# A change to a kernel

A Trainium2 kernel in raw Bass. Each change is traced through the code before it is run; then its result is given, and at the end why.

## The inputs

From the reference program:

~~~python
D_MODEL = 1024
BATCH = 1
SEQ = 512
DEPTH = 2
DEC_BATCH = 8
DEC_SEQ = 8
PAST_LEN = 4096
PAGE_SIZE = 128
N_META = 16
D_MIX = D_MODEL
D_A = D_MIX // 2
D_R = D_MIX - D_A
H_A = 4
DK = D_A // H_A
DV = D_A // H_A
CHUNK = 64
CONV_W = 4
NB_R = 8
BW_R = D_R // NB_R
C_RG = 8.0
D_FF = ((8 * D_MODEL // 3 + 127) // 128) * 128
D_IN = 4 * D_A + 2 * H_A + 2 * D_R
EPS = 1e-6
kernel_name = "hymba_deltanet_rglru_macaron_step"
_drawn_inputs = setup_inputs
def setup_inputs(seed: int = 0) -> dict:
    key = jax.random.key(seed)
    ks = iter(jax.random.split(key, 48))
    f32 = jnp.float32
    def nrm(shape, scale):
        return jax.random.normal(next(ks), shape, f32) * scale
    def gain(shape):
        return 1.0 + nrm(shape, 0.02)
    a_log = jnp.log(jax.random.uniform(next(ks), (DEPTH, H_A), f32, 1.0, 16.0))
    dtv = jnp.exp(jax.random.uniform(next(ks), (DEPTH, H_A), f32, math.log(1e-3), math.log(1e-1)))
    dt_bias = dtv + jnp.log(-jnp.expm1(-dtv))
    a_c = jax.random.uniform(next(ks), (DEPTH, D_R), f32, 0.9, 0.999)
    a_base = a_c ** (1.0 / C_RG)
    lru_lambda = jnp.log(a_base) - jnp.log1p(-a_base)
    return {
        'x_prompt': nrm((BATCH, SEQ, D_MODEL), 1.0),
        'x_sample': nrm((DEC_BATCH, DEC_SEQ, D_MODEL), 1.0),
        'state_delta': nrm((DEPTH, DEC_BATCH, H_A, DK, DV), 0.1),
        'state_delta_conv': nrm((DEPTH, DEC_BATCH, CONV_W - 1, 3 * D_A), 1.0),
        'state_lru': nrm((DEPTH, DEC_BATCH, D_R), 0.5),
        'state_lru_conv': nrm((DEPTH, DEC_BATCH, CONV_W - 1, D_R), 1.0),
        'meta_tokens': nrm((N_META, D_MODEL), 1.0),
        'norm_ffn1': gain((DEPTH, D_MODEL)),
        'w_ffn1_gate': nrm((DEPTH, D_MODEL, D_FF), D_MODEL ** -0.5),
        'w_ffn1_up': nrm((DEPTH, D_MODEL, D_FF), D_MODEL ** -0.5),
        'w_ffn1_down': nrm((DEPTH, D_FF, D_MODEL), D_FF ** -0.5),
        'norm_mix': gain((DEPTH, D_MODEL)),
        'w_in': nrm((DEPTH, D_MODEL, D_IN), D_MODEL ** -0.5),
        'conv_qkv': nrm((DEPTH, CONV_W, 3 * D_A), CONV_W ** -0.5),
        'a_log': a_log,
        'dt_bias': dt_bias,
        'norm_delta_out': gain((DEPTH, DV)),
        'conv_lru_w': nrm((DEPTH, CONV_W, D_R), CONV_W ** -0.5),
        'conv_lru_b': nrm((DEPTH, D_R), 0.01),
        'w_rgate': nrm((DEPTH, NB_R, BW_R, BW_R), BW_R ** -0.5),
        'b_rgate': nrm((DEPTH, D_R), 0.01),
        'w_igate': nrm((DEPTH, NB_R, BW_R, BW_R), BW_R ** -0.5),
        'b_igate': nrm((DEPTH, D_R), 0.01),
        'lru_lambda': lru_lambda,
        'w_out': nrm((DEPTH, D_MIX, D_MODEL), D_MIX ** -0.5),
        'norm_ffn2': gain((DEPTH, D_MODEL)),
        'w_ffn2_gate': nrm((DEPTH, D_MODEL, D_FF), D_MODEL ** -0.5),
        'w_ffn2_up': nrm((DEPTH, D_MODEL, D_FF), D_MODEL ** -0.5),
        'w_ffn2_down': nrm((DEPTH, D_FF, D_MODEL), D_FF ** -0.5),
        'norm_final': gain((D_MODEL,)),
    }
def setup_inputs(seed=0):
    import zlib
    import numpy as np
    out = dict(_drawn_inputs(seed))
    spreads = {}
    factors = {'norm_ffn1': 3.668,
     'norm_delta_out': 20.856,
     'b_rgate': 24.457,
     'b_igate': 8.0,
     'norm_ffn2': 5.239,
     'norm_final': 8.561}
    for name, (base, spread) in spreads.items():
        noise = np.random.default_rng([zlib.crc32(name.encode()), seed]).standard_normal(out[name].shape)
        drawn = base * np.exp(spread * noise) if base else spread * noise
        out[name] = __import__('jax').numpy.asarray(drawn.astype(out[name].dtype))
    for name, factor in factors.items():
        out[name] = (out[name] * factor).astype(out[name].dtype)
    return out
~~~

## The kernel

This version passes the check below. Parts that the changes do not touch are left out, as marked.

~~~python
from contextlib import ExitStack
import numpy as np
import concourse.bass as bass
from concourse import mybir
F32 = mybir.dt.float32
F32R = mybir.dt.float32r
ACT = mybir.ActivationFunctionType
ALU = mybir.AluOpType
P = 128
DEPTH, D, SEQ, N_META = 2, 1024, 512, 16
SEQS, SLEN = 8, 8
TP = N_META + SEQ
TS = SEQS * SLEN
T = TP + TS
HALF = T // 2
KT = D // P
FT = 22
FA, FB = 12, 10
H, DK, DR = 4, 128, 512
# ... lines 20 to 25 left out
CH = [TS, P, P, P, P, TP - 4 * P]
T0 = [TP, 0, P, 2 * P, 3 * P, 4 * P]
NCH = len(CH)
LEVELS = [[2, 4]] + [[2, 4, 8, 16, 32, 64]] * 4 + [[2, 4, 8]]
# ... lines 30 to 38 left out
U_MIX = 24
U_OUT = 8
U_LAYER = 2 * U_FFN + U_MIX + U_OUT
B_FFN = (0, U_FFN + U_MIX + U_OUT)
B_MIX = U_FFN
B_OUT = U_FFN + U_MIX
AB_LAYER, AB_FFN, AB_MIX, AB_OUT = 54, (0, 35), 19, 31
# ... lines 46 to 69 left out
def build(nc, I, O):
# ... lines 71 to 73 left out
    def sem(name):
        return ctx.enter_context(nc.semaphore(name))
    with ctx:
# ... lines 77 to 117 left out
        with ExitStack() as st:
# ... lines 119 to 122 left out
            em, attn0, nt, z_m, y0 = (sb(n, [P, H, P], F32, st) for n in ("em", "attn0", "nt", "z_m", "y0"))
# ... lines 124 to 129 left out
            after_r = sb("after_r", [P, 2, P], F32R, st)
            gr_hi, gr_lo = (sb(n, [P, H, P], F32R, st) for n in ("gr_hi", "gr_lo"))
# ... lines 132 to 141 left out
        pair = [ctx.enter_context(nc.psum_tensor(f"pair{n}", [P, 2, 512], F32)) for n in "ABCD"]
        PA0, PA1, PB0, PB1, PC0, PC1, PD0, PD1 = (pair[i // 2][:, i % 2, :] for i in range(8))
        w_loaded = [sem("w_loaded0"), sem("w_loaded1")]
        w_hi_done, w_lo_done, unit_done = (sem(n) for n in (
            "w_hi_done", "w_lo_done", "unit_done"))
        silu_done, prod_done, mid_hi_done, mid_done = (sem(n) for n in (
            "silu_done", "prod_done", "mid_hi_done", "mid_done"))
        h_hi_done, h_done, sq_hi_done, sq_done, ss_used = (sem(n) for n in (
# ... lines 150 to 157 stand in the diff
            "pad_done", "conv_step", "conv_done", "kqv_done"))
        wba_hi_done, wba_done, lg_done, lg_scaled, logit_done, kq_sq_done, kq_sum_done = (sem(n) for n in (
            "wba_hi_done", "wba_done", "lg_done", "lg_scaled", "logit_done", "kq_sq_done", "kq_sum_done"))
        tok_d, tok_a, gsum_done, gexp_done = (sem(n) for n in (
            "tok_d", "tok_a", "gsum_done", "gexp_done"))
        gelu_done, ri_done, lru_a, lru_d, silu_z_done = (sem(n) for n in (
            "gelu_done", "ri_done", "lru_a", "lru_d", "silu_z_done"))
        grhs_done, dt_done, em_done, emm_done, kq_done = (sem(n) for n in (
            "grhs_done", "dt_done", "em_done", "emm_done", "kq_done"))
        kt_done, vt_done, kdec_done, vscaled_done, nt_done, attn_done = (sem(n) for n in (
            "kt_done", "vt_done", "kdec_done", "vscaled_done", "nt_done", "attn_done"))
        y0_tmp, y0_done, z0_done, z_init, nz_done, p_done, zp_done, z_upd, zt_done, y_upd = (sem(n) for n in (
            "y0_tmp", "y0_done", "z0_done", "z_init", "nz_done", "p_done", "zp_done", "z_upd", "zt_done", "y_upd"))
        ks_done, qs_done, qs_scaled, r_done, zr_done, vnew_done, av_done, kv_done, s_done = (sem(n) for n in (
            "ks_done", "qs_done", "qs_scaled", "r_done", "zr_done", "vnew_done", "av_done", "kv_done", "s_done"))
        o_done, o_sq_done, o_step, o_rms_done, on_done, ot_done, og_done = (sem(n) for n in (
            "o_done", "o_sq_done", "o_step", "o_rms_done", "on_done", "ot_done", "og_done"))
        seg_done, kst_done, kstt_done, vseg_done, segkv_done, seg_s_done = (sem(n) for n in (
            "seg_done", "kst_done", "kstt_done", "vseg_done", "segkv_done", "seg_s_done"))
        oy_hi_done, oy_done = (sem(n) for n in (
            "oy_hi_done", "oy_done"))
        taken = [sem("taken" + n) for n in "ABCD"]
        block = ctx.enter_context(nc.Block())
        def lv(c, k):
            return sum(len(LEVELS[i]) for i in range(c)) + k
# ... lines 183 to 199 left out
        def head(t, n, m):
            return t[0:n, :, 0:m]
        def bank(b, n, m):
            return b[0:n, 0:H * m].rearrange("p (h m) -> p h m", h=H)
# ... lines 204 to 209 left out
                return e_gs[0:n, after * H:(after + 1) * H]
            if c == NCH - 1:
                return e_gt[0:n, after * H:(after + 1) * H]
            return e_g[0:n, after * 16 + (c - 1) * H:after * 16 + c * H]
        def seg_state(h, s):
            return (s0a if h < 2 else s0b)[:, h % 2, s, :]
        PARTS = ((P, slice(1, 5)), (CH[0], slice(0, 1)), (CH[5], slice(5, 6)))
# ... lines 217 to 223 stand in the diff
                    for s in range(2):
                        eng.wait_ge(w_lo_done, u + it * 2 + (s + 1))
                        eng.dma_start(w_raw[:, s, 0:n], src[at + it * 2 + s]).then_inc(w_loaded[s], 16)
            def ffn(l, f):
                u = l * U_LAYER + B_FFN[f]
                load(u, FA, I["wgu"], l * (4 * FT) + f * 2 * FT, KT * P)
                load(u + 2 * FA, KT // 2, I["wda"], l * (2 * KT) + f * KT, FA * P)
                load(u + (2 * FA + KT), FB, I["wgu"], l * (4 * FT) + (f * 2 * FT + 2 * FA), KT * P)
                load(u + (2 * FT + KT), KT // 2, I["wdb"], l * (2 * KT) + f * KT, FB * P)
            with eng.Fori(0, DEPTH) as l:
                ffn(l, 0)
                load(l * U_LAYER + B_MIX, U_MIX // 2, I["win"], l * U_MIX, KT * P)
                load(l * U_LAYER + B_OUT, U_OUT // 2, I["wout"], l * U_OUT, KT * P)
# ... lines 237 to 243 left out
        def _(eng):
            count = eng.alloc_register("awaited_count")
            def apart(sem, value):
                eng.reg_mov(count, value)
                eng.wait_ge(mask_loaded, 16)
                eng.wait_ge(sem, count)
            eng.dma_start(gain0[:, :], I["gain0"]).then_inc(gain_loaded, 16)
            eng.dma_start(mask[:, :, :], I["mask"]).then_inc(mask_loaded, 16)
            with eng.Fori(0, DEPTH) as l:
                eng.wait_ge(rstd_done, l * NORMS + 1)
                for dst, name in ((vec[:, :], "vec"), (w_ba[:, :], "wba"), (w_ri[:, :, :, :], "wri"),
                                  (conv_hist[:, :, :, :], "chist"), (lru_h0[:, :, :], "lru0")):
                    eng.dma_start(dst, I[name][l]).then_inc(small_loaded, 16)
                u = l * U_LAYER + B_MIX
                with eng.Fori(0, U_MIX // 2) as it:
# ... lines 259 to 263 left out
                eng.tensor_copy(after_r[:, 0, :], mask[:, M_GT, :])
                eng.tensor_copy(after_r[:, 1, :], mask[:, M_GTS, :])
                eng.wait_ge(tok_d, l * TOK_D + T_G)
                def spread(c):
                    n = CH[c]
                    if c:
                        eng.wait_ge(dt_done, l * NCH + c)
                    tri = bh(mask[0:n, M_TRIS if c == 0 else M_TRI, 0:n], H)
                    eng.tensor_tensor(head(gr_hi, n, n), tri, bc(g_hi[0:n, c, :].bitcast(F32), n), ALU.mult)
                    eng.tensor_tensor(head(gr_lo, n, n), tri, bc(g_lo[0:n, c, :], n), ALU.mult).then_inc(grhs_done, 1)
                spread(0)
                apart(lru_d, l * (4 * LRU_D) + 4 * LRU_D + 1)
                eng.dma_start(s0a[:, :, :, :], I["s0"][l * 2]).then_inc(s0a_loaded, 16)
                eng.dma_start(s0b, I["s0"][l * 2 + 1]).then_inc(s0b_loaded, 16)
                eng.dma_start(O["conv"][l], conv_new[:, :, :]).then_inc(states_out, 16)
                eng.dma_start(O["lru"][l], lru_new[:, :, :]).then_inc(states_out, 16)
                spread(1)
                spread(2)
                apart(seg_s_done, l * H + H)
                eng.dma_start(O["ds"][l * 2], s0a[:, :, :, :]).then_inc(states_out, 16)
                eng.dma_start(O["ds"][l * 2 + 1], s0b).then_inc(states_out, 16)
                for c in range(3, NCH):
                    spread(c)
                apart(s_done, l * NCH + NCH)
                eng.dma_start(O["dp"][l], s_p[:, :, :]).then_inc(states_out, 16)
        @block.scalar
        def _(eng):
# ... lines 291 to 305 left out
            def gate_up(u, ab, tg, n, prev):
                def gate(use, s):
                    eng.wait_ge(taken[s], use + 2)
# ... lines 309 to 326 left out
            def to_x(u, ab, n, norm, gain_col, prev):
                def evac(it, s):
                    if norm is not None:
                        m = it * 2 + s
                        eng.wait_ge(taken[s], ab + it + 2)
# ... lines 332 to 340 left out
            def ffn(l, f, prev):
                u, ab, tg = l * U_LAYER + B_FFN[f], l * AB_LAYER + AB_FFN[f], l * (2 * FT) + f * FT
# ... lines 343 to 345 left out
                eng.wait_ge(small_loaded, l * (16 * SMALL) + 16 * SMALL)
                return to_x(u + (2 * FT + KT), ab + (FT // 2 + 4), FB * P, l * NORMS + (1 + 2 * f), (V_NM, V_NN)[f], t)
            def mix(l, prev):
                u, ab = l * U_LAYER + B_MIX, l * AB_LAYER + AB_MIX
# ... lines 350 to 355 left out
                def evac_gate(c):
                    eng.wait_ge(taken[1], ab + (6 + c + 1) + 1)
                    eng.activation(y_s[:, c, :], y_s[:, c, :], ACT.Gelu_apprx_tanh).then_inc(gelu_done, 1)
                def evac_z(c):
                    eng.wait_ge(taken[c % 2], ab + (10 + c // 2 + 1) + 1)
                    eng.activation(z_s[:, c, :], z_s[:, c, :], ACT.Silu).then_inc(silu_z_done, 1)
# ... lines 362 to 367 left out
                def tok1():
                    n = l * TOK_D
                    eng.wait_ge(tok_d, n + T_ABS)
                    eng.activation(sp["e"][:, :], sp["abs"][:, :], ACT.Exp, scale=-1.0)
                    eng.activation(ea[:, :], vec[:, V_ALOG:V_ALOG + H], ACT.Exp)
                    eng.activation(tok["beta"][:, :, :], logit[:, :, 0:4], ACT.Sigmoid).then_inc(tok_a, 1)
                def tok2():
                    eng.wait_ge(gsum_done, l + 1)
                    eng.activation(e_g[:, :], PD0[:, 0:32], ACT.Exp)
                    eng.activation(e_gs[0:CH[0], :], PD0[0:CH[0], 32:40], ACT.Exp)
                    eng.activation(e_gt[0:CH[5], :], PD0[0:CH[5], 40:48], ACT.Exp)
                    eng.activation(e_last[:, :], PD0[:, 48:48 + SUM_G], ACT.Exp).then_inc(gexp_done, 1)
# ... lines 380 to 390 stand in the diff
                def lru_2(c):
                    eng.wait_ge(lru_d, ld + (c * LRU_D + 3) + 1)
                    eng.activation(lt[:, 0, :], lt[:, 3, :], ACT.Sqrt).then_inc(lru_a, 1)
                def turn(it, first):
                    for s in range(2):
                        split(u + it * 2 + s, s, KT * P)
                        prev(s) if first else evac_kqv(it * 2 - 3 + s)
                turn(0, True)
                root(l * NORMS + 1)
                w_ba_high()
                split(u + 2, 0, KT * P)
                split(u + 3, 1, KT * P)
                evac_kqv(0)
                with eng.Fori(2, 6) as it:
                    turn(it, False)
# ... lines 406 to 411 stand in the diff
                        if n % 2:
                            evac_gate((n - 14) // 2)
                    else:
                        evac_z(n - 22)
                    if n == 14:
                        squares()
                    if n == 15:
# ... lines 419 to 433 stand in the diff
                    if c < NCH:
# ... lines 435 to 450 stand in the diff
                eng.activation(packed(z_c, n, LEVELS[c][0]), lower(bank(PC0, n, n), LEVELS[c][0]), ACT.Copy)
                eng.activation(head(z_m, n, n), bank(PC0, n, n), ACT.Copy).then_inc(z_init, 1)
            def new_y(l, c, k):
                n = CH[c]
                for g in range(2):
                    hs = slice(2 * g, 2 * g + 2)
                    eng.wait_ge(zt_done, at(l, c, k, g))
                    eng.activation(y_c[c % 2][0:n, hs, 0:n], bank((PD0, PD1)[g], n, n)[:, hs], ACT.Copy).then_inc(y_upd, 1)
            def scale_qs(l, c):
                n = CH[c]
                if c == 0:
                    for h in range(H):
# ... lines 463 to 465 left out
                        eng.activation(ks_t[:, h % 2, :, :], (PB0, PB1)[h % 2][:, 0:2 * n].rearrange("p (k t) -> p k t", k=2), ACT.Copy).then_inc(kst_done, 1)
# ... lines 467 to 472 left out
            def o_squares(l, c):
                n = CH[c]
                eng.wait_ge(o_done, l * NCH + c + 1)
                for h in range(H):
                    ins = eng.activation(qs[0:n, h, :], o_s[0:n, h, :], ACT.Square, accum_out=o_ss[0:n, h:h + 1])
                ins.then_inc(o_sq_done, 1)
            def o_root(l, c):
                n = CH[c]
# ... lines 481 to 489 stand in the diff
                t = ffn(l, 0, lambda s: None)
                mix(l, t)
                t = to_x(l * U_LAYER + B_OUT, l * AB_LAYER + AB_OUT, KT * P, l * NORMS + 2, V_N2, lambda s: None)
                t(0)
                t(1)
                root(l * NORMS + 2)
                eng.wait_ge(states_out, l * (16 * 5) + 16 * 5)
# ... lines 497 to 501 left out
        def _(eng):
# ... lines 503 to 516 left out
            def gate_up(u, ab, cd, tg, n, prev):
                def gate(v, s):
                    eng.wait_ge(unit_done, v + 3)
                    eng.tensor_tensor(tiles(gate_s[:, s, :]), cols(s), tiles(rstd[:, :]), ALU.mult).then_inc(taken[s], 1)
                def up(v, use, t, k, s):
                    eng.wait_ge(unit_done, v + 3)
                    eng.tensor_tensor(tiles(up_s[:, :]), cols(2 + s), tiles(rstd[:, :]), ALU.mult).then_inc(taken[2 + s], 1)
                    eng.wait_ge(taken[2 + s], use + 2)
# ... lines 525 to 542 left out
            def to_x(u, ab, n, weight, norm, gain_col, prev):
                def evac(it, s):
                    m = it * 2 + s
                    eng.wait_ge(unit_done, u + m + 3)
                    eng.scalar_tensor_tensor(tiles(x[:, m, :]), cols(s), weight, tiles(x[:, m, :]), ALU.mult, ALU.add).then_inc(taken[s], 1)
                    if norm is not None:
                        eng.wait_ge(taken[s], ab + it + 2)
# ... lines 550 to 558 left out
            def ffn(l, f, prev):
                u, ab, cd, tg = l * U_LAYER + B_FFN[f], l * AB_LAYER + AB_FFN[f], l * CD_LAYER + CD_FFN[f], l * (2 * FT) + f * FT
# ... lines 561 to 563 left out
                eng.wait_ge(taken[1], ab + (FA // 2 + 4) + 1)
                eng.wait_ge(small_loaded, l * (16 * SMALL) + 16 * SMALL)
                return to_x(u + (2 * FT + KT), ab + (FT // 2 + 4), FB * P, 0.5, l * NORMS + (1 + 2 * f), (V_NM, V_NN)[f], t)
            def mix(l, prev):
                u, ab = l * U_LAYER + B_MIX, l * AB_LAYER + AB_MIX
                la, ld = l * (4 * LRU_A), l * (4 * LRU_D)
                def evac_conv(s, m, use, j, out=None):
# ... lines 571 to 574 left out
                    eng.tensor_tensor(samples(cp[:, s, :], 3, SLEN),
                                      pair[s][:, 1, TP - HALF:HALF].rearrange("p (b t) -> p b t", b=SEQS),
                                      seq(rstd[:, TP:T]), ALU.mult).then_inc(taken[s], 1)
                    eng.wait_ge(taken[s], use + 2)
# ... lines 579 to 582 left out
                    if out is None:
# ... lines 584 to 593 left out
                    if out is None:
# ... lines 595 to 599 left out
                def scaled(s, m, dst):
                    eng.wait_ge(unit_done, u + m + 3)
                    eng.tensor_tensor(tiles(dst), cols(s), tiles(rstd[:, :]), ALU.mult).then_inc(taken[s], 1)
# ... lines 603 to 656 left out
                def lru_1(c):
                    n = [ld + c * LRU_D]
                    eng.wait_ge(lru_a, la + (c * LRU_A + 4))
                    eng.tensor_tensor(lt[:, 2, :], lt[:, 2, :], xc(c), ALU.mult).then_inc(lru_d, 1)
                    eng.tensor_tensor(lt[:, 0, :], lt[:, 1, :], lt[:, 1, :], ALU.mult).then_inc(lru_d, 1)
                    eng.wait_ge(lru_d, n[0] + 3)
                    eng.scalar_tensor_tensor(lt[:, 3, :], lt[:, 0, :], 1.0, lt[:, 3, :], ALU.add, ALU.mult).then_inc(lru_d, 1)
                def lru_2(c):
                    base = ld + c * LRU_D
                    start = lambda i: seq(lt[:, i, TP:T])[:, :, 0]
                    eng.wait_ge(lru_a, la + (c * LRU_A + 5))
                    eng.tensor_tensor(lt[:, 2, :], lt[:, 2, :], lt[:, 0, :], ALU.mult).then_inc(lru_d, 1)
                    eng.tensor_tensor(h_start[:, :], start(1), lru_h0[:, c, :], ALU.mult).then_inc(lru_d, 1)
                    eng.wait_ge(lru_d, base + 6)
                    eng.tensor_tensor(start(2), start(2), h_start[:, :], ALU.add).then_inc(lru_d, 1)
                    eng.memset(start(1), 0.0).then_inc(lru_d, 1)
                    eng.wait_ge(lru_d, base + 8)
                    eng.tensor_tensor_scan(lt[:, 3, :], lt[:, 1, :], lt[:, 2, :], 0.0, ALU.mult, ALU.add).then_inc(lru_d, 1)
                    eng.wait_ge(lru_d, base + 9)
                    eng.tensor_copy(lru_new[:, c, 0:1], lt[:, 3, TP - 1:TP]).then_inc(lru_d, 1)
                    eng.tensor_copy(lru_new[:, c, 1:9], seq(lt[:, 3, TP:T])[:, :, SLEN - 1]).then_inc(lru_d, 1)
                    eng.wait_ge(gelu_done, l * 4 + (c + 1))
                    eng.tensor_tensor(y_s[:, c, :], y_s[:, c, :], lt[:, 3, :], ALU.mult).then_inc(lru_d, 1)
# ... lines 680 to 690 left out
                for m in range(12, U_MIX):
# ... lines 692 to 700 left out
                    else:
                        if m == 20:
                            eng.wait_ge(kq_sum_done, l + 1)
                        scaled(m % 2, m, z_s[:, m - 20, :])
                    if m == 12:
                        tok1a()
                    if m == 13:
# ... lines 708 to 721 stand in the diff
                    if new:
                        scale_v(l, c)
                    if old:
                        new_v(l, c - 1)
                    level(l, c, 0)
                    if old:
                        update(l, c - 1)
# ... lines 729 to 740 stand in the diff
                    eng.wait_ge(oy_hi_done, l * KT + (j + 1))
                    eng.tensor_tensor(mid_lo[:, j, :], kqv[:, 8 + j, :] if j < 4 else y_s[:, j - 4, :],
                                      mid_hi[:, j, :].bitcast(F32), ALU.subtract).then_inc(oy_done, 1)
            def tk(name, c):
                return tok[name][0:CH[c], c, :]
            def decays(l, c):
                n, lc = CH[c], l * NCH + c
                tri = bh(mask[0:n, M_TRIS if c == 0 else M_TRI, 0:n], H)
                eng.wait_ge(em_done, lc + 1)
                eng.tensor_tensor(head(em, n, n), head(em, n, n), tri, ALU.mult).then_inc(emm_done, 1)
            def start(l, c):
                n, lc, y = CH[c], l * NCH + c, y_c[c % 2]
                eng.wait_ge(emm_done, lc + 1)
                eng.wait_ge(kq_done, lc + 1)
                for h in range(H):
                    ins = eng.scalar_tensor_tensor(nt[0:n, h, 0:n], PC0[0:n, h * n:(h + 1) * n], tok["bk2"][0:n, c, h:h + 1],
                                                   em[0:n, h, 0:n], ALU.mult, ALU.mult)
                ins.then_inc(nt_done, 1)
                eng.wait_ge(nt_done, lc + 1)
                eng.tensor_tensor(head(y, n, n), head(nt, n, n), bh(mask[0:n, M_L1T, 0:n], H), ALU.mult).then_inc(y0_tmp, 1)
                eng.wait_ge(y0_tmp, lc + 1)
                eng.tensor_tensor(head(y, n, n), bh(mask[0:n, M_ID, 0:n], H), head(y, n, n), ALU.subtract).then_inc(y0_done, 1)
                eng.tensor_tensor(head(attn[c % 2], n, n), bank(PC1, n, n), head(em, n, n), ALU.mult).then_inc(attn_done, 1)
                eng.wait_ge(kt_done, lc + 1)
                eng.tensor_tensor(kdec[c % 2][0:n, :, :], bank(PD1, n, P), bc(tok_e(c, n, 1), P), ALU.mult).then_inc(kdec_done, 1)
            def scale_v(l, c):
                n, lc = CH[c], l * NCH + c
                eng.wait_ge(vt_done, lc + 1)
                eng.tensor_tensor(vn_s[c % 2][0:n, :, :], bank(PD0, n, P), bc(tk("nk", c), P), ALU.mult).then_inc(vscaled_done, 1)
            def level(l, c, k):
                if c == NCH or k >= len(LEVELS[c]):
                    return
                n, s = CH[c], LEVELS[c][k]
# ... lines 774 to 779 left out
                for g in range(2):
# ... lines 781 to 786 left out
                    z = lower(head(z_m, n, n), s)[:, hs]
                    eng.tensor_tensor(z, z, packed((PC0, PC1)[g], n, s)[:, hs], ALU.subtract).then_inc(z_upd, 1)
            def residual(l, c):
                n, lc = CH[c], l * NCH + c
# ... lines 791 to 794 left out
                eng.wait_ge(vscaled_done, lc + 1)
# ... lines 796 to 799 left out
            def new_v(l, c):
                n, lc = CH[c], l * NCH + c
                eng.wait_ge(zr_done, lc + 1)
                eng.tensor_tensor(v_new[0:n, :, :], bank(PB0, n, P), bc(tk("nb", c), P), ALU.mult).then_inc(vnew_done, 1)
            def update(l, c):
                n, lc = CH[c], l * NCH + c
                if c:
                    eng.wait_ge(kv_done, l * (NCH - 1) + c)
                    for h in range(H):
                        at = (c - 1) * H + h
                        ins = eng.scalar_tensor_tensor(s_p[:, h, :], s_p[:, h, :], e_last[:, at:at + 1],
                                                       PB1[:, h * P:(h + 1) * P], ALU.mult, ALU.add)
                    ins.then_inc(s_done, 1)
                    eng.wait_ge(s_done, l * NCH + (c + 1))
                eng.wait_ge(av_done, lc + 1)
                eng.wait_ge(qs_scaled, lc + 1)
                eng.tensor_tensor(o_s[0:n, :, :], qs[0:n, :, :], bank(PA0, n, P), ALU.add).then_inc(o_done, 1)
                if c == 0:
                    eng.wait_ge(vnew_done, lc + 1)
                    segments(l, 0)
            def o_mean(l, c):
                n = CH[c]
# ... lines 822 to 825 left out
            def o_norm(l, c):
                n, lc, st = CH[c], l * NCH + c, l * (3 * NCH) + 3 * c
                eng.wait_ge(o_rms_done, lc + 1)
# ... lines 829 to 835 left out
            def o_gate(l, c):
                n, t0 = CH[c], T0[c]
                eng.wait_ge(ot_done, l * NCH + c + 1)
                eng.scalar_tensor_tensor(kqv[:, 8:12, t0:t0 + n], bank(PA1, P, n), vec[:, V_ON:V_ON + 1],
# ... lines 840 to 842 left out
            def segments(l, h):
                n, i = CH[0], l * H + (h + 1)
                eng.tensor_tensor(vseg[0:n, :, :], bh(v_new[0:n, h, :], SEGS), bc(mask[0:n, M_GTS, IND], P), ALU.mult).then_inc(vseg_done, 1)
                eng.wait_ge(segkv_done, i)
                for s in range(SEGS):
                    at = (NCH - 1) * H + s * H + h
                    ins = eng.scalar_tensor_tensor(seg_state(h, s), seg_state(h, s), e_last[:, at:at + 1],
                                                   (PB0, PB1)[s // 4][:, (s % 4) * P:(s % 4 + 1) * P], ALU.mult, ALU.add)
                ins.then_inc(seg_s_done, 1)
            for t in taken:
                eng.sem_inc(t, 1)
            eng.sem_inc(lru_d, 1)
            eng.memset(eps[:, 0:1], EPS)
            eng.memset(eps[:, 1:2], EPS * DK)
            eng.memset(logit[:, :, :], 0.0)
# ... lines 858 to 866 stand in the diff
                t = ffn(l, 0, lambda s: None)
                mix(l, t)
                t = to_x(l * U_LAYER + B_OUT, l * AB_LAYER + AB_OUT, KT * P, 1.0, l * NORMS + 2, V_N2, lambda s: None)
                t(0)
                t(1)
                root(l * NORMS + 2)
                eng.wait_ge(states_out, l * (16 * 5) + 16 * 5)
# ... lines 874 to 880 left out
        def _(eng):
            def product(pr, s, nk, hi, lo, u, each=None):
                eng.wait_ge(w_lo_done, u + 3)
                for k in range(nk):
# ... lines 885 to 887 left out
                    for a, b in ((w_hi, hi), (w_hi, lo), (w_lo, hi)):
                        for half in range(2):
                            ins = eng.matmul(pair[pr][:, half, 0:HALF], a[:, s, w], b[:, k, half * HALF:(half + 1) * HALF],
                                             start=k == 0 and b is hi and a is w_hi, stop=k == nk - 1 and a is w_lo)
                ins.then_inc(unit_done, 1)
            def squares(s, nsq, first=False, last=False):
                eng.wait_ge(sq_done, nsq + 1)
                for part in (sq_hi, sq_lo):
                    for half in range(2):
                        ins = eng.matmul(pair[3][:, half, 0:HALF], ones_r[:, :], part[:, s, half * HALF:(half + 1) * HALF],
                                         start=first and part is sq_hi, stop=last and part is sq_lo)
                ins.then_inc(ss_used, 1)
            def gate_up(u, ab, cd, n, norm=None):
                def turn(it, first):
                    v = u + it * 4
                    for s in range(2):
                        eng.wait_ge(taken[s], ab + it + 1)
                        product(s, 0, KT, h_hi, h_lo, v + 2 * s, (lambda k: eng.wait_ge(h_done, norm * KT + (k + 1))) if first and s == 0 and norm is not None else None)
                        if first and s == 1 and norm is not None:
                            eng.wait_ge(rms_done, norm + 1)
                        eng.wait_ge(taken[2 + s], cd + it + 1)
# ... lines 909 to 912 left out
            def to_x(u, ab, nk, norm, wait0):
                def turn(it, first):
                    for s in range(2):
                        eng.wait_ge(taken[s], ab + it + 1)
                        product(s, s, nk, mid_hi, mid_lo, u + it * 2 + s, wait0 if first and s == 0 else None)
                        if norm is not None and not (first and s == 0):
# ... lines 919 to 922 left out
                if norm is not None:
                    return lambda: squares(1, norm * KT + (KT - 1), last=True)
            def ffn(l, f, norm):
                u, ab, cd, tg = l * U_LAYER + B_FFN[f], l * AB_LAYER + AB_FFN[f], l * CD_LAYER + CD_FFN[f], l * (2 * FT) + f * FT
# ... lines 927 to 930 left out
            def mix(l, last_squares):
                u, ab = l * U_LAYER + B_MIX, l * AB_LAYER + AB_MIX
                norm = l * NORMS + 1
                eng.wait_ge(taken[0], ab + 1)
                product(0, 0, KT, h_hi, h_lo, u, lambda k: eng.wait_ge(h_done, norm * KT + (k + 1)))
                last_squares()
                eng.wait_ge(taken[1], ab + 1)
                product(1, 1, KT, h_hi, h_lo, u + 1)
                with eng.Fori(1, 6) as it:
                    for s in range(2):
                        eng.wait_ge(taken[s], ab + it + 1)
                        product(s, s, KT, h_hi, h_lo, u + it * 2 + s)
                def logits():
                    eng.wait_ge(wba_done, l + 1)
                    for k in range(KT):
                        for a, b in ((w_ba_hi, h_hi), (w_ba_hi, h_lo), (w_ba_lo, h_hi)):
                            for half in range(2):
                                ins = eng.matmul(pair[2][0:8, half, 0:HALF], a[:, k * 8:k * 8 + 8], b[:, k, half * HALF:(half + 1) * HALF],
                                                 start=k == 0 and a is w_ba_hi and b is h_hi, stop=k == KT - 1 and a is w_ba_lo)
                    ins.then_inc(lg_done, 1)
                def turn_logits():
                    eng.wait_ge(lg_scaled, l + 1)
                    for c in range(NCH):
                        n, t0 = CH[c], T0[c]
                        ins = eng.matmul(PC0[0:n, c * 8:c * 8 + 8], z_s[0:8, 0, t0:t0 + n], mask[0:8, M_ID, 0:8], start=True, stop=True)
                    ins.then_inc(logit_done, 1)
                def kq_sums():
                    for j in range(8):
                        eng.wait_ge(kq_sq_done, l * 8 + (j + 1))
                        for c in range(NCH):
                            n, t0 = CH[c], T0[c]
# ... lines 962 to 964 left out
                def g_sums():
                    g, ns, nr = tok["g"], CH[0], CH[5]
# ... lines 967 to 969 left out
                    mm(PD0[:, 0:16], mask[:, M_TRI, :], g4)
                    mm(PD0[:, 16:32], mask[:, M_GT, :], g4)
                    mm(PD0[0:ns, 32:36], mask[0:ns, M_TRIS, 0:ns], g[0:ns, 0, :])
                    mm(PD0[0:ns, 36:40], mask[0:ns, M_GTS, 0:ns], g[0:ns, 0, :])
                    mm(PD0[0:nr, 40:44], mask[0:nr, M_TRI, 0:nr], g[0:nr, 5, :])
                    mm(PD0[0:nr, 44:48], mask[0:nr, M_GT, 0:nr], g[0:nr, 5, :])
                    mm(PD0[:, 48:64], mask[:, M_ONE, :], g4)
                    mm(PD0[:, 64:68], mask[0:nr, M_ONE, :], g[0:nr, 5, :])
                    mm(PD0[:, 68:68 + SEGS * H], mask[0:ns, M_ONE, :], g_seg[0:ns, :, :].rearrange("p s h -> p (s h)")).then_inc(gsum_done, 1)
# ... lines 979 to 990 left out
                for n in range(12, U_MIX):
                    eng.wait_ge(taken[n % 2], ab + n // 2 + 1)
                    product(n % 2, n % 2, KT, h_hi, h_lo, u + n)
                    if n == 12:
                        turn_logits()
                    if n == 15:
                        kq_sums()
# ... lines 998 to 1003 stand in the diff
                        start(l, c)
                    if old:
                        old_state(l, c - 1)
                    if new:
                        first_z(l, c)
                    if old:
                        z_r(l, c - 1)
                    level(l, c, 0)
                    if old:
                        update(l, c - 1)
                    level(l, c, 1)
                    if c == 1:
                        segments(l, 1)
                    level(l, c, 2)
                    if c == 1:
                        segments(l, 2)
# ... lines 1020 to 1025 stand in the diff
                        turn_z(l, c, len(LEVELS[c]) - 1)
            count = eng.alloc_register("awaited_count")
            def wait(c, sem, value):
                if CH[c] < P:
                    eng.reg_mov(count, value)
                    eng.wait_ge(init_done, 2)
                    value = count
                eng.wait_ge(sem, value)
            def mm(out, a, b):
                return eng.matmul(out, a, b, start=True, stop=True)
            def start(l, c):
                n, lc, t0 = CH[c], l * NCH + c, T0[c]
                tt = slice(t0, t0 + n)
                if c == 0:
                    wait(c, lru_a, l * (4 * LRU_A) + (3 * LRU_A + 2))
                else:
                    wait(c, y_upd, l * (2 * LV) + 2 * lv(c, 0))
                for h in range(H):
                    mm(PC0[0:n, h * n:(h + 1) * n], kqv[:, 4 + h, tt], kqv[:, 4 + h, tt])
# ... lines 1045 to 1060 stand in the diff
                wait(c, y0_done, lc + 1)
                for h in range(H):
                    ins = eng.transpose(PC0[0:n, h * n:(h + 1) * n], y_c[c % 2][0:n, h, 0:n], mask[0:n, M_ID, 0:n])
                ins.then_inc(z0_done, 1)
            def level(l, c, k):
                if c == NCH or k >= len(LEVELS[c]):
                    return
                n, s = CH[c], LEVELS[c][k]
                if k:
                    turn_z(l, c, k - 1)
                    z = lower(head(z_m, n, n), s)
                else:
                    wait(c, z_init, l * NCH + c + 1)
                    wait(c, attn_done, l * NCH + c + 1)
# ... lines 1075 to 1079 left out
                for g in range(2):
                    wait(c, p_done, at(l, c, k, g))
                    if k:
                        wait(c, y_upd, at(l, c, k - 1, g))
# ... lines 1084 to 1086 left out
            def turn_z(l, c, k):
                n = CH[c]
                for g in range(2):
                    wait(c, z_upd, at(l, c, k, g))
                    if k:
                        wait(c, y_upd, at(l, c, k - 1, g))
                    else:
                        wait(c, (vscaled_done, kdec_done)[g], l * NCH + c + 1)
                    for h in (2 * g, 2 * g + 1):
                        ins = eng.transpose((PD0, PD1)[g][0:n, h * n:(h + 1) * n], z_m[0:n, h, 0:n], mask[0:n, M_ID, 0:n])
                    ins.then_inc(zt_done, 1)
            def old_state(l, c):
                n, t0 = CH[c], T0[c]
                if c:
                    wait(c, s_done, l * NCH + c)
                    wait(c, og_done, l * NCH + c)
                    for h in range(H):
                        ins = mm(PA0[0:n, h * P:(h + 1) * P], kqv[:, 4 + h, t0:t0 + n], s_p[:, h, :])
                    ins.then_inc(ks_done, 1)
                    for h in range(H):
                        ins = mm(PA1[0:n, h * P:(h + 1) * P], kqv[:, 8 + h, t0:t0 + n], s_p[:, h, :])
                    ins.then_inc(qs_done, 1)
                    return
                wait(c, s0a_loaded, l * 16 + 16)
                wait(c, s0b_loaded, l * 16 + 16)
                def turn_head(h):
                    wait(c, kst_done, l * H + (h + 1))
                    eng.transpose(PA0[0:n, h * P:(h + 1) * P], ks_t[:, h % 2, 0, :], mask[:, M_ID, :])
                    eng.transpose(PA1[0:n, h * P:(h + 1) * P], ks_t[:, h % 2, 1, :], mask[:, M_ID, :]).then_inc(kstt_done, 1)
                for h in range(H):
                    out = (PB0, PB1)[h % 2][:, 0:2 * n].rearrange("p (k t) -> p k t", k=2)
                    for s in range(SEGS):
                        a, b = s * SLEN, (s + 1) * SLEN
# ... lines 1120 to 1124 left out
            def z_r(l, c):
                n = CH[c]
                wait(c, r_done, l * NCH + c + 1)
                wait(c, y_upd, l * (2 * LV) + 2 * lv(c + 1, 0))
# ... lines 1129 to 1131 left out
            def update(l, c):
                n = CH[c]
                wait(c, vnew_done, l * NCH + c + 1)
                if c:
                    for h in range(H):
                        ins = mm(PB1[:, h * P:(h + 1) * P], kdec[c % 2][0:n, h, :], v_new[0:n, h, :])
# ... lines 1138 to 1143 left out
            def segments(l, h):
                i, n = l * H + (h + 1), CH[0]
                wait(0, vseg_done, i)
                if h:
                    wait(0, seg_s_done, i - 1)
                mm(PB0[:, :], kdec[0][0:n, h, :], vseg[0:n, 0:4, :])
                mm(PB1[:, :], kdec[0][0:n, h, :], vseg[0:n, 4:8, :]).then_inc(segkv_done, 1)
            def o_turned(l, c):
                n = CH[c]
                wait(c, on_done, l * NCH + c + 1)
# ... lines 1154 to 1161 left out
            with eng.Fori(0, DEPTH) as l:
                t = ffn(l, 0, l * NORMS)
                mix(l, t)
                t = to_x(l * U_LAYER + B_OUT, l * AB_LAYER + AB_OUT, KT, l * NORMS + 2,
# ... lines 1166 to 1177 left out
def _layout(a):
# ... lines 1179 to 1186 left out
        after = n1[l + 1] if l + 1 < DEPTH else a["norm_final"]
# ... lines 1188 to 1214 left out
    return {"xT": x.T.reshape(KT, P, T), "gain0": _per_tile(n1[0]), "mask": chunk_masks(), "vec": np.stack(vec),
# ... lines 1216 to 1229 left out
def kernel(**inputs):
# ... lines 1231 to 1234 left out
    I = {n[3:]: nc.dram_tensor(n, v.shape, mybir.dt.from_np(v.dtype), kind="ExternalInput").ap() for n, v in arrays.items()}
    O = {n: nc.dram_tensor(f"out_{n}", s, F32, kind="ExternalOutput").ap() for n, s in _OUTS.items()}
    build(nc, I, O)
    r = _run(nc, [arrays], core_ids=[0])
    return _results({n: r.results[0][f"out_{n}"] for n in _OUTS})
~~~

## The check

Each version is built for the chip and then run in the instruction-level simulator with its race detector on. The run must end, and the outputs must be finite and agree with the reference within bounds. A version can fail by a data race, a semaphore race, a deadlock, NaN or inf, wrong values, a read of memory that it has not written, or a refusal by the build. The simulator fills memory that was never written with NaN and refuses most reads of bytes that still belong to an earlier tile.

## Change 1, to the kernel above

~~~diff
--- before.py
+++ after.py
@@ -150,8 +150,9 @@
             "h_hi_done", "h_done", "sq_hi_done", "sq_done", "ss_used"))
         rms_done, rstd_done, init_done = (sem(n) for n in (
             "rms_done", "rstd_done", "init_done"))
-        x_loaded, gain_loaded, mask_loaded, small_loaded, s0a_loaded, s0b_loaded = (sem(n) for n in (
-            "x_loaded", "gain_loaded", "mask_loaded", "small_loaded", "s0a_loaded", "s0b_loaded"))
+        x_loaded = [sem(f"x_loaded{k}") for k in range(KT)]
+        gain_loaded, mask_loaded, small_loaded, s0a_loaded, s0b_loaded = (sem(n) for n in (
+            "gain_loaded", "mask_loaded", "small_loaded", "s0a_loaded", "s0b_loaded"))
         states_out, y_out, y_stored = (sem(n) for n in (
             "states_out", "y_out", "y_stored"))
         pad_done, conv_step, conv_done, kqv_done = (sem(n) for n in (
@@ -217,7 +218,7 @@
         @block.sync
         def _(eng):
             for k in range(KT):
-                eng.dma_start(x[:, k, :], I["xT"][k]).then_inc(x_loaded, 16)
+                eng.dma_start(x[:, k, :], I["xT"][k]).then_inc(x_loaded[k], 16)
             eng.sem_inc(w_lo_done, 2)
             def load(u, pairs, src, at, n):
                 with eng.Fori(0, pairs) as it:
@@ -380,11 +381,12 @@
                     eng.wait_ge(tok_d, l * TOK_D + T_SS)
                     eng.activation(tok["nk"][:, :, :], kq_ss[:, :, 0:4], ACT.Sqrt, bias=eps[:, 0:1])
                     eng.activation(tok["nq"][:, :, :], kq_ss[:, :, 4:8], ACT.Sqrt, bias=eps[:, 1:2], scale=float(DK)).then_inc(tok_a, 1)
-                def lru_1(c):
+                def lru_gates(c):
                     eng.wait_ge(ri_done, l * 4 + (c + 1))
                     eng.wait_ge(lru_d, ld + c * LRU_D + 1)
                     eng.activation(tiles(lt[:, 1, :]), cols(2), ACT.Sigmoid, bias=vec[:, V_BR + c:V_BR + c + 1]).then_inc(lru_a, 1)
                     eng.activation(tiles(lt[:, 2, :]), cols(3), ACT.Sigmoid, bias=vec[:, V_BI + c:V_BI + c + 1]).then_inc(lru_a, 1)
+                def lru_decay(c):
                     eng.wait_ge(lru_a, la + (c * LRU_A + 1))
                     eng.activation(lt[:, 3, :], lt[:, 1, :], ACT.Tanh, scale=lam8[:, c:c + 1]).then_inc(lru_a, 1)
                     eng.activation(lt[:, 1, :], lt[:, 1, :], ACT.Exp, scale=lam8[:, 4 + c:5 + c]).then_inc(lru_a, 1)
@@ -406,6 +408,8 @@
                 for n in range(12, U_MIX + 2):
                     if n < U_MIX:
                         split(u + n, n % 2, KT * P)
+                    if n == U_MIX:
+                        lru_gates(3)
                     if n < 15:
                         evac_kqv(n - 3)
                     elif n < 22:
@@ -419,15 +423,20 @@
                         tok1()
                     if n == 17:
                         tok2()
-                    if n >= 18:
-                        (lru_2 if n % 2 else lru_1)((n - 18) // 2)
+                    if 18 <= n < U_MIX:
+                        if n % 2:
+                            lru_2((n - 18) // 2)
+                        else:
+                            lru_gates((n - 18) // 2)
+                            lru_decay((n - 18) // 2)
+                decays(l, 0)
                 for c in range(NCH + 1):
-                    if c < NCH:
-                        decays(l, c)
                     if c:
                         scale_qs(l, c - 1)
                     if c < NCH:
                         first_z(l, c)
+                        if c == 0:
+                            lru_decay(3)
                         new_y(l, c, 0)
                     if c:
                         o_squares(l, c - 1)
@@ -435,16 +444,22 @@
                         new_y(l, c, 1)
                     if c:
                         o_root(l, c - 1)
+                    if c == 0:
+                        lru_2(3)
+                    if c < NCH - 1 and len(LEVELS[c]) < 4:
+                        decays(l, c + 1)
                     if c < NCH:
                         for k in range(2, len(LEVELS[c])):
                             new_y(l, c, k)
+                            if k == 3:
+                                decays(l, c + 1)
                 eng.wait_ge(og_done, l * NCH + NCH)
                 for j in range(KT):
                     eng.activation(mid_hi[:, j, :], kqv[:, 8 + j, :] if j < 4 else y_s[:, j - 4, :], ACT.Copy).then_inc(oy_hi_done, 1)
             def decays(l, c):
                 n = CH[c]
                 eng.wait_ge(dt_done, l * NCH + c + 1)
-                eng.activation(head(em, n, n), bank(PD0, n, n), ACT.Exp).then_inc(em_done, 1)
+                eng.activation(head(em, n, n), bank(PB1, n, n), ACT.Exp).then_inc(em_done, 1)
             def first_z(l, c):
                 n = CH[c]
                 eng.wait_ge(z0_done, l * NCH + c + 1)
@@ -481,9 +496,9 @@
                 eng.wait_ge(o_step, l * (3 * NCH) + (3 * c + 1))
                 eng.activation(o_rms[0:n, :], o_ms[0:n, :], ACT.Sqrt, bias=eps[0:n, 0:1]).then_inc(o_rms_done, 1)
             eng.wait_ge(gain_loaded, 16)
-            eng.wait_ge(x_loaded, 16 * KT)
             eng.wait_ge(init_done, 1)
             for k in range(KT):
+                eng.wait_ge(x_loaded[k], 16)
                 new_x(k, k % 2, gain0[:, k:k + 1], k)
             root(0)
             with eng.Fori(0, DEPTH) as l:
@@ -708,14 +723,13 @@
                         tok1b()
                     if m == 15:
                         tok2()
-                    if m >= 16:
+                    if 16 <= m < 22:
                         (lru_2 if m % 2 else lru_1)((m - 16) // 2)
                 eng.memset(s_p[:, :, :], 0.0).then_inc(s_done, 1)
-                eng.wait_ge(silu_z_done, l * 4 + 4)
+                decays(l, 0)
                 for c in range(NCH + 1):
                     new, old = c < NCH, c > 0
                     if new:
-                        decays(l, c)
                         start(l, c)
                     if old:
                         residual(l, c - 1)
@@ -729,12 +743,18 @@
                     level(l, c, 1)
                     if old:
                         o_mean(l, c - 1)
+                    if c == 0:
+                        lru_1(3)
+                        lru_2(3)
+                        eng.wait_ge(silu_z_done, l * 4 + 4)
                     level(l, c, 2)
                     if old:
                         o_norm(l, c - 1)
                     level(l, c, 3)
                     if old:
                         o_gate(l, c - 1)
+                    if c < NCH - 1:
+                        decays(l, c + 1)
                     level(l, c, 4)
                     level(l, c, 5)
                 for j in range(KT):
@@ -858,9 +878,9 @@
             eng.memset(kq_ss[:, :, :], 0.0).then_inc(init_done, 1)
             eng.wait_ge(mask_loaded, 16)
             eng.tensor_copy(ones_r[:, :], mask[:, M_ONE, :]).then_inc(init_done, 1)
-            eng.wait_ge(x_loaded, 16 * KT)
             eng.wait_ge(gain_loaded, 16)
             for k in range(KT):
+                eng.wait_ge(x_loaded[k], 16)
                 new_x(k, k % 2, gain0[:, k:k + 1], k)
             root(0)
             with eng.Fori(0, DEPTH) as l:
@@ -998,6 +1018,7 @@
                         g_sums()
                     if n >= 16 and n % 2 == 0:
                         ri((n - 16) // 2)
+                decays(l, 0)
                 for c in range(NCH + 1):
                     new, old = c < NCH, c > 0
                     if new:
@@ -1020,6 +1041,8 @@
                     level(l, c, 3)
                     if old:
                         o_turned(l, c - 1)
+                    if c < NCH - 1:
+                        decays(l, c + 1)
                     level(l, c, 4)
                     level(l, c, 5)
                     if new:
@@ -1045,16 +1068,23 @@
                 for h in range(H):
                     ins = mm(PC1[0:n, h * n:(h + 1) * n], kqv[:, 4 + h, tt], kqv[:, 8 + h, tt])
                 ins.then_inc(kq_done, 1)
-                wait(c, grhs_done, lc + 1)
-                for part in (gr_hi, gr_lo):
-                    ins = eng.matmul(bank(PD0, n, n), after_r[0:n, c == 0, 0:n], head(part, n, n), start=part is gr_hi, stop=part is gr_lo)
-                ins.then_inc(dt_done, 1)
                 for h in range(H):
                     ins = eng.transpose(PD1[0:n, h * P:(h + 1) * P], kqv[:, 4 + h, tt], mask[:, M_ID, :])
                 ins.then_inc(kt_done, 1)
+            def decays(l, c):
+                n, lc = CH[c], l * NCH + c
+                if c == 0:
+                    wait(c, taken[1], l * AB_LAYER + AB_MIX + (U_MIX // 2 + 1))
+                elif c == 2:
+                    wait(c, seg_s_done, l * H + H)
+                elif c > 2:
+                    wait(c, s_done, l * NCH + c - 1)
+                wait(c, grhs_done, lc + 1)
+                for part in (gr_hi, gr_lo):
+                    ins = eng.matmul(bank(PB1, n, n), after_r[0:n, c == 0, 0:n], head(part, n, n), start=part is gr_hi, stop=part is gr_lo)
+                ins.then_inc(dt_done, 1)
             def first_z(l, c):
                 n, lc, t0 = CH[c], l * NCH + c, T0[c]
-                wait(c, em_done, lc + 1)
                 for h in range(H):
                     ins = eng.transpose(PD0[0:n, h * P:(h + 1) * P], kqv[:, h, t0:t0 + n], mask[:, M_ID, :])
                 ins.then_inc(vt_done, 1)
~~~

### Trace

1. Hunks in order.
- Semaphores: `x_loaded` becomes a list of KT=8 names.
- Sync: the DMA of tile k increments `x_loaded[k]`.
- Scalar: `lru_1` is split into `lru_gates` (reads PSUM `cols(2)`, `cols(3)`; writes `lt` 1 and 2) and `lru_decay` (`lt` 3 and 1).
- Scalar, projection loop: `lru_gates(3)` at n=24, and the LRU calls stop at n=23.
- Scalar, chunk loop: `decays(l, 0)` ahead of it; `lru_decay(3)` after `first_z(l, 0)`; `lru_2(3)` after the `new_y(l, c, 1)` part of c=0; `decays(l, c + 1)` later.
- Scalar `decays` reads PB1 instead of PD0.
- Scalar and Vector preambles wait `x_loaded[k]` per tile.
- Vector: LRU calls stop at m=21; `lru_1(3)`, `lru_2(3)` and the `silu_z_done` wait move behind level 1 of c=0; `decays` runs a chunk ahead.
- Tensor: `decays` leaves `start`, writes PB1 with its own waits, and is issued a chunk ahead; `first_z` loses its `em_done` wait.

2. Input loads. Each `x_loaded[k]` gets one DMA worth 16, and both engines wait 16 before `new_x(k, ...)` of the same k. One DMA per semaphore leaves no mixed count; the Trainium skill's DMA page says only the full 16 means landed, and 16 is what is awaited. Seven more semaphores join a list of roughly a hundred, against the 256 on the core, of which some are reserved. This closes.

3. Does `decays(l, 0)` on Tensor overwrite PB1 while unit 23 is still in it? Pair B belongs to odd units. `taken[1]` starts at 1, and unit 23 begins after `ab + 23//2 + 1` = ab+12. Its evacuation raises the count to ab+13. The new wait is `AB_MIX + (U_MIX // 2 + 1)` = ab+13, which is exactly that evacuation. Closed.

4. Is PB1 still being read when the next chunk's decays writes it? With `em_done` gone from `first_z`, the chain is Scalar `em_done`, Vector `emm_done`, Vector `y0_done`, and Tensor waits `y0_done` at lc+1 inside `first_z`. So Tensor passes chunk c only after Scalar read PB1. For c=2 the wait is `seg_s_done` at l*4+4, behind the last segment read of PB1. For c=3 it is `s_done` at l*6+2. `s_done` gets 1 from the `memset` and 1 per chunk c≥1, so 2 means `update(l, 1)` has read PB1. No conflict here.

5. Gate banks. Tensor `start(l, 0)` writes PC0 after `lru_a` reaches `3 * LRU_A + 2`. Per c the Scalar increments are two gates, Tanh, Exp and Sqrt, so LRU_A is 5 and the value is 17. `lru_gates(3)` at n=24 raises 15 to 17, so pairs C and D are read out before `start`. `first_z` writes PD0 later than that. The gates wait `lru_d` for c=2, whose Vector half stands at m=21, ahead of this point. Closed.

6. Where does the pool engine's order stand against the new one? It issues `spread(0)`, then `apart(lru_d, l * (4 * LRU_D) + 4 * LRU_D + 1)`, then some DMAs, then `spread(1)`. Per c Vector increments `lru_d` 3 times in `lru_1` and 8 in `lru_2`, so LRU_D is 11. That agrees with `base + 9` before the final three increments. For l=0 the wait is 45: 1 from `sem_inc` and all 44. Hence `grhs_done` reaches 1 early, but 2 only after Vector `lru_2(3)` ends.

7. Who needs `grhs_done` = 2? Tensor in the iteration c=0. Its printed order is `start(l, 0)`, `first_z`, `level(l, 0, 0)`, `level(l, 0, 1)`, levels 2 and 3 (returning at once because `LEVELS[0]` is `[2, 4]`), then `decays(l, 1)` with `wait(c, grhs_done, lc + 1)` = 2, then levels 4 and 5, and only then `turn_z(l, c, len(LEVELS[c]) - 1)` = `turn_z(l, 0, 1)`. Tensor thus holds `turn_z(l, 0, 1)` behind `spread(1)`, and `spread(1)` behind the end of `lru_2(3)`.

8. Can Vector finish `lru_2(3)` meanwhile? In c=0 Vector does decays, start, `scale_v`, levels 0 and 1, then `lru_1(3)`. That waits `lru_a` for 3*5+4 = 19, which is Scalar `lru_decay(3)`. Scalar places it right after `first_z(l, 0)`, which needs only `z0_done`. So `lru_1(3)` runs, and `lru_d` goes from 34 to 37. Vector `lru_2(3)` then opens with `wait_ge(lru_a, la + (c * LRU_A + 5))` = 20, which is Scalar `lru_2(3)`'s Sqrt.

9. When does Scalar reach `lru_2(3)`? In c=0: `decays(l, 0)` before the loop, `first_z`, `lru_decay(3)`, `new_y(l, 0, 0)`, `new_y(l, 0, 1)`, then `if c == 0: lru_2(3)`. `new_y(l, 0, 1)` waits `zt_done` for `at(l, 0, 1, g)`. The body of `at` is left out, but its use with `z_upd`, `p_done` and `y_upd`, each raised once per g and level, together with `2 * lv(c, 0)` elsewhere, fixes it as a count including level 1's own increment. `zt_done` is raised only in `turn_z`: twice for level 0, called at the start of `level(l, 0, 1)`, giving 2. The third and fourth come from `turn_z(l, 0, 1)`, the call held in step 7.

10. The ring by values in l=0: Tensor at `grhs_done` ≥ 2 (has 1); pool at `lru_d` ≥ 45 (has 37); Vector at `lru_a` ≥ 20 (has 19); Scalar at `zt_done` ≥ 3 (has 2). Could another increment open it? `lru_a` rises only in Scalar's LRU functions, `lru_d` only in Vector's plus the initial 1, and `grhs_done` only in `spread`. Each engine takes its instructions in program order past a semaphore wait, so nothing behind a wait can rescue it. Before the change every LRU step finished before the chunk loop, which kept the pool's wait harmless.

11. Remaining place: the `silu_z_done` wait moved behind level 1 on Vector. It is met by n=25 on Scalar, ahead of the chunk loop, so it adds no block of its own.

12. Weighing. The bank moves and the load split are ordered. The four-engine wait ring in chunk 0 of the first layer depends on no timing, and no output can be finished before it. The forecast is that the run stops there with Tensor, pool, Vector and Scalar each waiting on the next.

Verdict before the run: it deadlocks (chance of passing: 4 in 100).

### Result

The version deadlocked.

~~~text
DeadlockException: Deadlock detected!
simulate(): machine quiescent with 12 timeline(s) still parked — deadlock:
  Core 0: PL waits for DVE, DVE waits for ACT, ACT waits for PE, PE waits for PL.
  The program has branches, so an instruction said to be still to come may never run.
  Core 0: PL is stuck at I-10928 (FusedRegOps, just before kernel.py:277): lru_d (Sem151) is 37 and must be >= 45. DVE I-3426 (TensorTensor, kernel.py:675) adds 1 on each pass of its loop, and DVE is stuck in that loop at I-3638; 43 more instructions would add to it.
  Core 0: DVE is stuck at I-3638 (TensorTensor, kernel.py:683): lru_a (Sem150) is 19 and must be >= 20. ACT I-1382 (Activation, kernel.py:387) adds 1 on each pass of its loop, and ACT is stuck in that loop at I-1527; 19 more instructions would add to it.
  Core 0: ACT is stuck at I-1527 (Activation, kernel.py:473): zt_done (Sem172) is 2 and must be >= 3. PE I-7809 (Matmult, kernel.py:1126) adds 1 on each pass of its loop, and PE
~~~

## Trying a fix

Steps 7 to 10 found this ring: `lru_d` 37 of 45, `lru_a` 19 of 20, `zt_done` 2 of 3; the cut message hides Tensor's wait. Scalar's `lru_2(3)` must precede `new_y(l, 0, 1)`. Step 4 missed `old_state(l, 0)`, which writes PB1 before `first_z(l, 1)`; it needs `em_done`.

~~~diff
--- before.py
+++ after.py
@@ -439,4 +439,6 @@
                             lru_decay(3)
                         new_y(l, c, 0)
+                        if c == 0:
+                            lru_2(3)
                     if c:
                         o_squares(l, c - 1)
@@ -445,6 +447,4 @@
                     if c:
                         o_root(l, c - 1)
-                    if c == 0:
-                        lru_2(3)
                     if c < NCH - 1 and len(LEVELS[c]) < 4:
                         decays(l, c + 1)
@@ -1138,4 +1138,5 @@
                     ins.then_inc(qs_done, 1)
                     return
+                wait(c, em_done, l * NCH + 2)
                 wait(c, s0a_loaded, l * 16 + 16)
                 wait(c, s0b_loaded, l * 16 + 16)
~~~

Vector already brought `lru_d` to 37 with Scalar parked in `new_y(l, 0, 1)`, so the earlier Sqrt finds its wait met and frees Vector, pool and Tensor in turn. The new `em_done` wait needs only Scalar's `decays(l, 1)`, which follows `new_y(l, 0, 1)` and precedes `scale_qs(l, 0)`, so it adds no ring. The risk is an unseen memory overlap between `lt` and chunk buffers, or segment order in left-out lines. Chance of passing: 80 in 100.

The patched version passed the check.

The run confirms that the ring is gone. It did not test either hunk alone, and the patched version was not run on a chip. Moving `lru_2(3)` cures the deadlock. That `old_state(l, 0)` needs `em_done` rests on left-out lines in its loop. The patch leaves the pool's order as it was: `apart(lru_d, ...)` still precedes `spread(1)`, so chunk 0's last `turn_z` waits for the whole LRU. That pool order is another place to mend.

## Why change 1 failed

The deciding rule comes from the code and the message: an engine stays at an unmet wait, and nothing behind that wait in its program order can meet it. Before the change the LRU ended ahead of the chunk loop, and Tensor computed each chunk's decays only in that chunk's own `start`. The Trainium skill's page on hangs lists unsatisfiable semaphore waits among their causes, so a chip would hang as well (not run).

The trace in hindsight. The forecast was right; steps 6 to 10 decided it.

Step 4 holds for the write it asks about, that of the next chunk's `decays`, but its "No conflict here" is too wide. The `y0_done` wait it relies on stands in `first_z(l, 1)`, behind `old_state(l, 0)`, whose `out = (PB0, PB1)[h % 2]` includes PB1. No printed wait ahead of that loop covers Scalar's read for chunk 1; lines inside the loop are left out. The wait `wait(c, em_done, l * NCH + 2)` orders that read first in the patched version. No run shows the race. Step 12's "The bank moves and the load split are ordered" is therefore not borne out for the bank moves by the printed lines; the load split is ordered.

Step 9 inferred the left-out `at`; the message confirms 3.

To carry over. When work is moved into a later loop and another step is issued a trip ahead, follow each wait through every engine's program order, including a helper queue the diff leaves alone. When a result moves to another PSUM bank, check each write to that bank that precedes the wait for its reader.
